# A change to a kernel

A Trainium2 kernel in raw Bass. Each change is traced through the code before it is run; then its result is given, and at the end why.

## The inputs

From the reference program:

~~~python
D_MODEL = 1024
BATCH = 1
SEQ = 256
DEPTH = 1
HEAD_DIM = 64
ROPE_THETA = 500000.0
LN_EPS = 1e-5
NSA_HEADS = 8
NSA_KV_HEADS = 2
CMP_LEN = 32
CMP_STRIDE = 16
CMP_HIDDEN = 128
SEL_BLOCK = 64
SEL_COUNT = 16
WINDOW = 512
NSA_Q_CHUNK = 64
FORCE_BONUS = 1e4
DSA_HEADS = 4
IDX_HEADS = 8
IDX_DIM = 32
DSA_TOPK_MAX = 256
DSA_Q_CHUNK = 128
MEM_HEADS = 4
MEM_LEN = 256
PEER_HEADS = 8
PEER_N_KEYS = 128
PEER_KEY_DIM = 256
PEER_TOPK = 16
PEER_CHUNK = 128
PEER_N_EXPERTS = PEER_N_KEYS * PEER_N_KEYS
DEEPNORM_ALPHA = (2.0 * DEPTH) ** 0.25
DEEPNORM_BETA = (8.0 * DEPTH) ** -0.25
IN_SPLITS = (
    NSA_HEADS * HEAD_DIM,
    6 * NSA_KV_HEADS * HEAD_DIM,
    3 * NSA_HEADS,
    DSA_HEADS * HEAD_DIM,
    2 * HEAD_DIM,
    IDX_HEADS * IDX_DIM,
    IDX_DIM,
    IDX_HEADS,
    MEM_HEADS * HEAD_DIM,
)
IN_WIDTH = sum(IN_SPLITS)
kernel_name = 'hybrid_nsa_dsa_mem_peer_deepnorm'
_drawn_inputs = setup_inputs
def setup_inputs(seed: int = 0) -> dict:
    key = jax.random.key(seed)
    ks = jax.random.split(key, 24)
    f32 = jnp.float32
    d = HEAD_DIM
    nrm = lambda k, shape, s: jax.random.normal(k, shape, f32) * s
    x = nrm(ks[0], (BATCH, SEQ, D_MODEL), 1.0)
    mem = nrm(ks[1], (BATCH, MEM_LEN, D_MODEL), 1.0)
    start = jax.random.randint(ks[2], (BATCH, 1), 0, 2048)
    positions = (start + jnp.arange(SEQ)[None, :]).astype(jnp.int32)
    half = PEER_KEY_DIM // 2
    return {
        'x': x,
        'mem': mem,
        'positions': positions,
        'w_in': nrm(ks[3], (DEPTH, D_MODEL, IN_WIDTH), D_MODEL ** -0.5),
        'nsa_pe_k': nrm(ks[4], (DEPTH, CMP_LEN, d), 0.1),
        'nsa_pe_v': nrm(ks[5], (DEPTH, CMP_LEN, d), 0.1),
        'nsa_cmp_w1_k': nrm(ks[6], (DEPTH, CMP_LEN * d, CMP_HIDDEN), (CMP_LEN * d) ** -0.5),
        'nsa_cmp_w2_k': nrm(ks[7], (DEPTH, CMP_HIDDEN, d), CMP_HIDDEN ** -0.5),
        'nsa_cmp_w1_v': nrm(ks[8], (DEPTH, CMP_LEN * d, CMP_HIDDEN), (CMP_LEN * d) ** -0.5),
        'nsa_cmp_w2_v': nrm(ks[9], (DEPTH, CMP_HIDDEN, d), CMP_HIDDEN ** -0.5),
        'w_mem_kv': nrm(ks[10], (DEPTH, D_MODEL, 2 * MEM_HEADS * d), D_MODEL ** -0.5),
        'w_out': nrm(ks[11], (DEPTH, D_MODEL, D_MODEL), D_MODEL ** -0.5 * DEEPNORM_BETA),
        'ln1_g': 1.0 + nrm(ks[12], (DEPTH, D_MODEL), 0.02),
        'ln1_b': nrm(ks[13], (DEPTH, D_MODEL), 0.02),
        'peer_w_query': nrm(ks[14], (DEPTH, D_MODEL, PEER_HEADS * PEER_KEY_DIM), D_MODEL ** -0.5),
        'peer_sub_keys_1': nrm(ks[15], (DEPTH, PEER_N_KEYS, half), half ** -0.5),
        'peer_sub_keys_2': nrm(ks[16], (DEPTH, PEER_N_KEYS, half), half ** -0.5),
        'peer_u': nrm(ks[17], (DEPTH, PEER_N_EXPERTS, D_MODEL), D_MODEL ** -0.5),
        'peer_v': nrm(ks[18], (DEPTH, PEER_N_EXPERTS, D_MODEL), DEEPNORM_BETA),
        'ln2_g': 1.0 + nrm(ks[19], (DEPTH, D_MODEL), 0.02),
        'ln2_b': nrm(ks[20], (DEPTH, D_MODEL), 0.02),
    }
def setup_inputs(seed=0):
    import zlib
    import numpy as np
    out = dict(_drawn_inputs(seed))
    spreads = {}
    factors = {'nsa_pe_k': 6.483, 'ln2_g': 2.842, 'ln2_b': 2.949}
    for name, (base, spread) in spreads.items():
        noise = np.random.default_rng([zlib.crc32(name.encode()), seed]).standard_normal(out[name].shape)
        drawn = base * np.exp(spread * noise) if base else spread * noise
        out[name] = jnp.asarray(drawn.astype(out[name].dtype))
    for name, factor in factors.items():
        out[name] = (out[name] * factor).astype(out[name].dtype)
    return out
~~~

## The kernel

This version passes the check below. Parts that the changes do not touch are left out, as marked.

~~~python
from contextlib import ExitStack
from itertools import chain
import numpy as np
import concourse.bass as bass
import concourse.mybir as mybir
F32 = mybir.dt.float32
F32R = mybir.dt.float32r
I32 = mybir.dt.int32
U32 = mybir.dt.uint32
ALU = mybir.AluOpType
ACT = mybir.ActivationFunctionType
AX_X = mybir.AxisListType.X
P = 128
D = 1024
S = 256
T = S // P
KD = D // P
# ... lines 18 to 20 left out
NC = (S - CMP_LEN) // CMP_STRIDE + 1
LP = CMP_LEN * HD // P
MEM = 256
TOPK_DSA = min(256, S // 4)
IDX_H, IDX_D = 8, 32
PH = 8
NK = 128
TK = 16
ALPHA = 2.0 ** 0.25
EPS = 1e-5
NEG = -1e38
TAKEN = -3e38
TWO_PI = (6.28125, 0.0019350051879882812, 2 * np.pi - 6.28125 - 0.0019350051879882812)
PI_IN = 3.1415925
N0 = 33
NROUTE = 29
NTURN = 30
FILL_AT = (54, 55, 57, 66, 68, 68, 76, 79, 79, 86, 89, 89, 97, 99, 99, 106, 109, 109, 119, 120, 120, 123, 124,
           124, 127, 128, 129, 130, 131,)
GN = S // 4
UR, UH = 5, 3
VR, VH = 8, 4
GB = 3
DVE_PAIR, ACT_PAIR = (0, 1), (2, 3)
POOL_FIRST = (2, 3)
ACT_HOT = ((0,), ())
POOL_LOW = range(5, 26, 3)
GROUP_AT = [N0 + g * (123 - N0) // 63 for g in range(GN)]
NT = 4
MAGIC = 1.5 * 2 ** 23
C_NQ, C_KC, C_KS, C_KW, C_DQ, C_KD = 0, 512, 640, 768, 896, 1152
C_IQ, C_IK = 1216, 1472
C_VC, C_VS, C_VW, C_VD, C_GATE, C_IW = 1504, 1632, 1760, 1888, 1952, 1976
C_ALL = 1984
# ... lines 55 to 93 left out
A_X = A_TT + SLOTS * S
A_PT = A_X + 1024
A_CX = A_PT + 1024
A_RT = A_CX + 1728
A_H = A_RT + 960
A_MQ = A_H + T * C_ALL
# ... lines 100 to 105 stand in the diff
RING = 7
A_XT1 = 16384
A_S1 = A_XT1 + 1024
A_EX = A_S1 + 2048
A_R = A_EX + 1024
A_EQ = A_R + 1472
A_END = A_EQ + PH * HK * (NLEAD + NCAND)
A_XT0 = A_WMQ
A_V = A_ALL - 1024
ALL4, PAIRS, EVEN, ODD = (0, 1, 2, 3), ((0, 1), (2, 3)), (0, 2), (1, 3)
UNITS = ([(0, kind, g, ALL4) for kind in ("sel", "win") for g in range(2)]
         + [(0, "dsa", 0, EVEN), (0, "dsa", 0, ODD)]
         + [(1, kind, g, hs) for kind in ("sel", "win") for hs in PAIRS for g in range(2)]
         + [(0, "mem", 0, EVEN), (0, "mem", 0, ODD)]
         + [(1, "dsa", 0, EVEN), (1, "dsa", 0, ODD), (1, "mem", 0, EVEN), (1, "mem", 0, ODD)])
NU = len(UNITS)
FIRST1 = 6
MEM0 = 14
DSA1 = 16
TURNS = ([("u", 0), ("u", 1), ("u", 2), ("u", 3), ("u", 4), ("u", 5), ("u", 6), ("u", 7),
# ... lines 126 to 132 stand in the diff
        def sb(name, shape, dt=F32):
            return ctx.enter_context(nc.sbuf_tensor(name, shape, dt))
        def sem(name):
            return ctx.enter_context(nc.semaphore(name))
# ... lines 137 to 140 left out
        lo = nc.alloc_sbuf_tensor_at("lo", [P, VR, 1024], F32R, offset=slab_at)
        hi = nc.alloc_sbuf_tensor_at("hi", [P, VH, 1024], F32R, offset=slab_at + 4 * 8320)
        hi_raw = slab[:, 8320:12416].rearrange("p (b n) -> p b n", b=VH)
        x1hl = nc.alloc_sbuf_tensor_at("x1hl", [P, KD, 2, S], F32R, offset=slab_at + 4 * 12416)
        xs_at = nc.sbuf_base
        xs = sb("xs", [P, T, D])
        ahl_at = nc.sbuf_base
        ahl_raw = sb("ahl_raw", [P, 1024])
        ahl = nc.alloc_sbuf_tensor_at("ahl", [P, 2, 2, S], F32R, offset=ahl_at)
        gel = sb("gel", [P, 2, S])
        hot2 = nc.alloc_sbuf_tensor_at("hot2", [P, 2, 4, P], F32R, offset=ahl_at)
        pair = nc.alloc_sbuf_tensor_at("pair", [P, 2, 4, 2, P], F32R, offset=slab_at + 4 * 4096)
# ... lines 153 to 157 left out
        ps = ctx.enter_context(nc.psum_tensor("ps", [P, 8, 512], F32))
        def ar(at, n):
            return arena[:, at:at + n]
# ... lines 161 to 164 left out
        def small(n):
            at[0] += n
            assert at[0] <= 8320 - 6144 - K_ALL
# ... lines 168 to 183 left out
        gcoef = small(16)
        pe_sb = small(2 * LP).rearrange("p (a l) -> p a l", a=2)
        assert at[0] <= 8320 - 6144 - K_ALL - 4 * S
# ... lines 187 to 193 stand in the diff
        w_t = ar(A_WIN, KD * C_ALL).rearrange("p (k n) -> p k n", k=KD)
        arena_at = slab_at - 4 * A_ALL
        w_lo = nc.alloc_sbuf_tensor_at("w_lo", [P, KD, C_ALL], F32R, offset=arena_at)
        w_hi = {1: nc.alloc_sbuf_tensor_at("w_hi1", [P, KD, 512], F32R, offset=slab_at),
                2: nc.alloc_sbuf_tensor_at("w_hi2", [P, KD, 512], F32R, offset=slab_at + 4 * 8320),
                3: nc.alloc_sbuf_tensor_at("w_hi3", [P, KD, CHUNKS[3][1]], F32R, offset=arena_at + 4 * A_MQ)}
        xT_hi = nc.alloc_sbuf_tensor_at("xT_hi", [P, KD, S], F32R, offset=slab_at + 4 * 4096)
# ... lines 201 to 206 stand in the diff
        rawf = slab[:, 0:4096]
        w_mk = rawf[:, 0:2048].rearrange("p (k n) -> p k n", k=KD)
        w_mv = rawf[:, 2048:4096].rearrange("p (k n) -> p k n", k=KD)
        oT = [rawf[:, 1024 * t:1024 * (t + 1)] for t in range(T)]
        sc = [(rawf[:, 2048:4096] if t == 0 else ar(A_S1, 2048)).rearrange("p (b n) -> p b n", b=2 * PH)
# ... lines 212 to 218 left out
        rt = ar(A_RT, 960)
        flat = ar(A_RT, 960).rearrange("p (a l g b) -> p a l g b", a=2, l=LP, g=2)
        TT = ar(A_TT, SLOTS * S).rearrange("p (s t) -> p s t", s=SLOTS)
        xb = [ar(A_X, 512), ar(A_X + 512, 512), ar(A_X2, 512)]
        PT = ar(A_PT, 1024).rearrange("p (b n) -> p b n", b=2)
        rl = [ar(A_PT, 1024).rearrange("p (i a s) -> p i a s", i=4, a=2),
              ar(A_RING + 5 * 1024, 2048).rearrange("p (i a s) -> p i a s", i=4, a=2)]
        ocs = [oh[:, 1 - t, :, :, :].rearrange("p a b c -> p (a b c)") for t in range(T)]
        ghk = ar(A_CX, 32)
        ghv = ar(A_CX + 32, 256).rearrange("p (g j b) -> p g j b", g=2, j=4)
        vbd = ar(A_CX + 288, 512).rearrange("p (g j n) -> p g j n", g=2, j=4)
        pc = ar(A_CX + 800, 120).rearrange("p (h b) -> p h b", h=8)
        pcp = ar(A_CX + 920, 256).rearrange("p (h b) -> p h b", h=8)
        pcT = ar(A_CX + 1176, 512).rearrange("p (t g s) -> p t g s", t=T, g=2)
# ... lines 233 to 235 left out
        x1T = [ar(A_XT0, 1024).rearrange("p (k t) -> p k t", k=KD), ar(A_XT1, 1024).rearrange("p (k t) -> p k t", k=KD)]
        V = ar(A_V, 512).rearrange("p (t b k) -> p t b k", t=T, b=2 * PH)
        IX = ar(A_V + 512, 512).bitcast(U32).rearrange("p (t b k) -> p t b k", t=T, b=2 * PH)
        IF = ar(A_R, 256).rearrange("p (b k) -> p b k", b=2 * PH)
        cand = ar(A_R + 256, PH * NCAND).rearrange("p (h c) -> p h c", h=PH)
        cande = ar(A_R + 656, PH * NCAND).rearrange("p (h c) -> p h c", h=PH)
        tv = ar(A_R + 1056, 128).rearrange("p (h k) -> p h k", h=PH)
        ti = ar(A_R + 1184, 128).bitcast(U32).rearrange("p (h k) -> p h k", h=PH)
        tf = ar(A_R + 1312, 128).rearrange("p (h k) -> p h k", h=PH)
        gs = ar(A_R + 1440, 16)
        ex = ar(A_EX, 768).rearrange("p (t a s) -> p t a s", t=T, a=3)
        te = ar(A_EX + 768, 256).rearrange("p (t h k) -> p t h k", t=T, h=PH)
        eq = [ar(A_EQ, PH * HK * NLEAD), ar(A_EQ + PH * HK * NLEAD, PH * HK * NCAND)]
        assert A_END <= A_WMQ
        G = arena[:, :].rearrange("p (c t) -> p c t", c=NK)
        ln2_sb = ar(0, 2048).rearrange("p (a n) -> p a n", a=2)
        a_tail = nc.alloc_sbuf_tensor_at("a_tail", [P, NT, 2, S], F32R, offset=slab_at - 4 * (A_ALL - 2048))
        bnst = ar(4096, T * 12).rearrange("p (t a n) -> p t a n", t=T, a=2)
        mean2 = ar(4096 + 12 * T, T * 2).rearrange("p (t n) -> p t n", t=T)
        l_const, l_pos, l_pe, l_x = sem("l_const"), sem("l_pos"), sem("l_pe"), sem("l_x")
        l_mT, l_wmk, l_wmv, l_wmq = (sem(n) for n in ("l_mT", "l_wmk", "l_wmv", "l_wmq"))
        l_w = [sem(f"l_wtok{n}") for n in range(len(CHUNKS))]
        l_first = [sem(f"l_first{k}") for k in range(KD // 2)]
        l_second = [sem(f"l_second{k}") for k in range(KD // 2)]
        l_w1, l_w2, l_wo, l_ln1 = sem("l_w1"), sem("l_w2"), sem("l_wo"), sem("l_ln1")
        l_ring = [sem(f"l_ring{b}") for b in range(RING)]
        l_sk, l_ln2 = sem("l_sk"), sem("l_ln2")
        warm_zero = sem("warm_zero")
        pe_proj, h_saved = sem("pe_proj"), sem("h_saved")
        x_hi, x_lo, wt_hi, wt_lo = sem("x_hi"), sem("x_lo"), sem("wt_hi"), sem("wt_lo")
        pe_memp, mem_saved = sem("pe_memp"), sem("mem_saved")
# ... lines 267 to 277 left out
        pe_pT, pT_saved, pe_pv = sem("pe_pT"), sem("pT_saved"), sem("pe_pv")
        nsa_scaled, pair_scaled, pe_mix = sem("nsa_scaled"), sem("pair_scaled"), sem("pe_mix")
        var1, root1 = sem("var1"), sem("root1")
# ... lines 281 to 286 stand in the diff
        pool_first, pool_hot = sem("pool_first"), sem("pool_hot")
        act_dist = sem("act_dist")
# ... lines 289 to 305 left out
        def last_of(t, k):
            return max(u for u in range(NU) if UNITS[u][0] == t and UNITS[u][1] == k)
        def nth(*event):
            return TURNS.index(event)
        def gate_banks(g):
            return slice(2 + 2 * (g % GB), 4 + 2 * (g % GB))
        def gated_by(c):
            return 4 * sum(at_ <= c for at_ in GROUP_AT)
# ... lines 314 to 316 left out
        def u_rest_of(c):
            b = c % UR
            return lo[:, b, :] if b < 4 else hi[:, 3, :]
        def pool_lows(c):
            return sum(b <= c for b in POOL_LOW)
        def v_slot(c):
            return (c + 4) % VR
        def v_hi_slot(c):
            return (3, 2, 0, 1)[c % VH]
        block = ctx.enter_context(nc.Block())
        @block.sync
        def _(sp):
            for k in range(0, KD, 2):
                sp.dma_start(xT_sb[:, k:k + 2, :], xT[:, k:k + 2, :]).then_inc(l_first[k // 2], 16)
                sp.dma_start(w_t[:, k:k + 2, 0:512], w_tok[:, k:k + 2, 0:512]).then_inc(l_first[k // 2], 16)
            for k in range(0, KD, 2):
                sp.dma_start(w_t[:, k:k + 2, 512:1024], w_tok[:, k:k + 2, 512:1024]).then_inc(l_second[k // 2], 16)
            for n, (c0, w) in list(enumerate(CHUNKS))[2:]:
                sp.dma_start(w_t[:, :, c0:c0 + w], w_tok[:, :, c0:c0 + w]).then_inc(l_w[n], 16)
            sp.dma_start(memT_sb, memT).then_inc(l_mT, 16)
            sp.wait_ge(pe_proj, T * len(CHUNKS) - 2)
            sp.dma_start(w_mk, w_memk).then_inc(l_wmk, 16)
            sp.dma_start(w_mv, w_memv).then_inc(l_wmv, 16)
            sp.wait_ge(pe_proj, T * len(CHUNKS) - 1)
            sp.dma_start(w1[:, 0], w1k).then_inc(l_w1, 16)
            sp.dma_start(w1[:, 1], w1v).then_inc(l_w1, 16)
            sp.wait_ge(pe_proj, T * len(CHUNKS))
# ... lines 344 to 353 stand in the diff
                sp.dma_start(u_raw(c), uT[c]).then_inc(u_in[c % UR], 16)
            for j in range(RING - 2):
                load_query(j)
            sp.wait_ge(pe_hid, 2)
            sp.dma_start(ln_sb, ln1.partition_broadcast(P)).then_inc(l_ln1, 16)
            sp.wait_ge(idx_read, 16)
            for j in range(RING - 2, RING):
# ... lines 361 to 379 stand in the diff
                if c == 0:
                    sp.wait_ge(pe_g, GN)
                elif c == 2:
                    sp.wait_ge(pre_gated, GN)
                elif 4 <= c < VR:
                    sp.wait_ge(pe_h, (NK - 2, NK - 1, NK, NK - 4)[c - 4])
                elif c >= VR:
                    sp.wait_ge(pe_y, c - VR + 1)
                sp.dma_start(raw[:, v_slot(c), :], pv[c]).then_inc(v_in[c % VR], 16)
            for t in range(T):
                for half in range(2):
                    cs = slice(half * 512, (half + 1) * 512)
                    sp.wait_ge(y_ready, 2 * t + half + 1)
                    sp.dma_start(out[t * P:(t + 1) * P, cs], xs[:, t, cs]).then_inc(stored, 16)
            sp.wait_ge(stored, 32 * T)
        @block.gpsimd
        def _(pool):
# ... lines 397 to 401 left out
            pool.dma_start(subk_sb, subk).then_inc(l_sk, 16)
            def onehots(g):
# ... lines 404 to 407 left out
                    if q == POOL_FIRST[-1]:
                        ins.then_inc(pool_first, 1)
# ... lines 410 to 415 stand in the diff
                                        ).then_inc(u_lo_pool, 1)
            pool.wait_ge(table_ready, 1)
            for g in range(GN):
# ... lines 419 to 422 left out
        def _(pe):
            def mm(o, lhsT, rhs, start, stop):
                return nc.tensor.matmul(o, lhsT, rhs, start=start, stop=stop, skip_group_check=True)
            def advance(work, n):
                for _ in range(n):
                    next(work, None)
            def project_first():
                for k in range(KD):
                    if k % 2 == 0:
                        pe.wait_ge(l_first[k // 2], 32)
                    for t in range(T):
                        last = mm(ps[:, 4 + t, :], xT_sb[:, k, t * P:(t + 1) * P], w_t[:, k, 0:512], k == 0, k == KD - 1)
                        if k == KD - 1:
                            last.then_inc(pe_proj, 1)
            def project(i0, i1):
                for i in range(i0, i1):
# ... lines 439 to 447 left out
                    for k in range(KD):
# ... lines 449 to 451 left out
                        ts = slice(t * P, (t + 1) * P)
                        products = ((xT_hi[:, k, ts], w_hi[n][:, k, :]), (xT_lo[:, k, ts], w_hi[n][:, k, :]),
                                    (xT_hi[:, k, ts], w_lo[:, k, c0:c0 + w]))
                        for m, ops in enumerate(products):
                            last = mm(ps[:, 4 + i % 2, 0:w], *ops, k == 0 and m == 0, k == KD - 1 and m == 2)
# ... lines 457 to 594 left out
            def turn(u):
# ... lines 596 to 598 left out
                pe.wait_ge(pT_saved, nth("u", u))
                for b in range(n):
                    last = nc.tensor.transpose(ps[:, 2, b * P:(b + 1) * P], xb[u % 3][:, b * P:(b + 1) * P], ident)
                last.then_inc(pe_pT, 1)
            def outputs(u):
                t, k, g, heads = UNITS[u]
                nb = width(t, k) // P
                pe.wait_ge(pT_saved, nth("u", u) + 1)
# ... lines 607 to 612 left out
                for i, j in enumerate(heads):
                    for b in range(nb):
                        if k == "sel":
                            v = h[:, b, C_VS + g * HD:C_VS + (g + 1) * HD]
                        elif k == "win":
                            v = h[:, b, C_VW + g * HD:C_VW + (g + 1) * HD]
                        elif k == "dsa":
# ... lines 620 to 624 left out
                        else:
                            c0 = (0 if k == "dsa" else S) + j * HD
# ... lines 627 to 629 left out
                        last = mm(o, PT[:, u % 2, n * P:(n + 1) * P], v, first, True)
                last.then_inc(pe_pv, 1)
            def turn_out(t, part):
                if part == 0:
# ... lines 634 to 636 left out
                pe.wait_ge(pT_saved, nth("o", t, part))
                for i in range(4):
                    last = nc.tensor.transpose(ps[:, 2, i * P:(i + 1) * P],
                                               ocs[t][:, (4 * part + i) * P:(4 * part + i + 1) * P], ident)
                last.then_inc(pe_pT, 1)
            def mix(t):
# ... lines 643 to 646 left out
                else:
                    pe.wait_ge(exp_done, NU)
                for part in parts:
                    pe.wait_ge(pT_saved, nth("o", t, part) + 1)
                    for half in range(2):
                        for k in range(4 * part, 4 * part + 4):
                            first, final = (part, k % 4) == (parts[0], 0), (part, k % 4) == (parts[1], 3)
                            last = mm(ps[:, 4 * (1 - t) + half, :], oT[t][:, k * P:(k + 1) * P],
# ... lines 655 to 658 left out
            def turn_x1(t):
# ... lines 660 to 662 left out
                pe.wait_ge(pT_saved, nth("x", t, 0))
                for part in range(2):
                    for i in range(4):
# ... lines 666 to 692 stand in the diff
            project_first()
            for _ in project(2, DONE[0]):
                pass
# ... lines 696 to 801 left out
            advance(mix1, 8)
            turn_out(1, 1)
# ... lines 804 to 814 stand in the diff
                else:
                    pe.wait_ge(u_lo, c + 1 - pool_lows(c))
                if c >= 2:
                    pe.wait_ge(gelu_done, c - 1)
                for k in range(KD):
                    ks = slice(k * P, (k + 1) * P)
                    ws = ((hi[:, c % UH, ks], 0), (hi[:, c % UH, ks], 1), (u_rest_of(c)[:, ks], 0))
                    for m, (w, part) in enumerate(ws):
                        last = mm(ps[:, c % 2, 0:S], w, x1hl[:, k, part, :], k == 0 and m == 0,
# ... lines 824 to 831 left out
            def gates(g):
# ... lines 833 to 838 left out
                for q in range(4):
                    last = mm(banks[:, q // 2, (q % 2) * S:(q % 2 + 1) * S], hot2[:, g % 2, q, :],
                              pair[:, g % 2, q, :, :].rearrange("p a n -> p (a n)"), q % 2 == 0, True)
                last.then_inc(pe_g, 1)
            pe.wait_ge(x1_split, 4)
            for c in range(NK):
                if c == NTURN:
                    turn_routes()
                for g in range(GN):
                    if GROUP_AT[g] == c:
                        gates(g)
                expert_in(c)
            def expert_out(c):
# ... lines 852 to 854 left out
                for t in range(T):
                    for m, (part, v) in enumerate(((0, vh), (0, vl), (1, vh))):
                        for half in range(2):
                            last = mm(ps[:, 4 + 2 * t + half, :], ahl[:, c % 2, part, t * P:(t + 1) * P],
                                      v[:, half * 512:(half + 1) * 512], c == 0 and m == 0, c == NK - 1 and m == 2)
                last.then_inc(pe_y, 1)
            pe.wait_ge(pre_gated, GN)
            for c in range(NK - NT):
                expert_out(c)
            for t, halves in ((0, (0, 1)), (1, (0,)), (1, (1,))):
                for c in range(NK - NT, NK):
# ... lines 866 to 868 left out
                    for m, (part, v) in enumerate(((0, vh), (0, vl), (1, vh))):
                        for half in halves:
                            last = mm(ps[:, 4 + 2 * t + half, :], at_[:, part, :], v[:, half * 512:(half + 1) * 512],
# ... lines 872 to 874 left out
        def _(act):
# ... lines 876 to 878 left out
            def save_projection(t, n):
# ... lines 880 to 882 left out
                nc.scalar.copy(h[:, t, c0:c0 + w], ps[:, 4 + i % 2, 0:w]).then_inc(h_saved, 1)
# ... lines 884 to 887 left out
            def save_memory(m):
                act.wait_ge(pe_memp, m + 1)
                nc.scalar.copy(mq[:, MEM_PART[m], m % 2, :], ps[:, 4 + m % 2, 0:S]).then_inc(mem_saved, 1)
            def save_tokens(t, q):
                act.wait_ge(pe_tr, t * 4 + q + 1)
                v = ps[:, q if t == 0 else 3, :].rearrange("p (s n) -> p s n", s=4)
                if q < 3:
                    nc.scalar.copy(TT[:, 4 * q:4 * q + 4, t * P:(t + 1) * P], v).then_inc(tr_saved, 1)
                else:
                    nc.scalar.copy(TT[0:64, 12:16, t * P:(t + 1) * P], v[0:64])
                    if t == 0:
                        nc.scalar.copy(TT[64:128, 12:16, 0:P - 1], v[64:128, :, 1:P]).then_inc(tr_saved, 1)
                    else:
                        nc.scalar.copy(TT[64:128, 12:16, P - 1:2 * P - 1], v[64:128]).then_inc(tr_saved, 1)
# ... lines 902 to 918 left out
            def save_cmp(t):
                act.wait_ge(pe_cT, t + 1)
                nc.scalar.copy(pcT[:, t, :, :], ps[:, 3, 256:512].rearrange("p (g s) -> p g s", g=2)
# ... lines 922 to 932 left out
            def save_turn(u):
                t, k, g, heads = UNITS[u]
                n = len(heads) * width(t, k)
                act.wait_ge(pe_pT, nth("u", u) + 1)
                if u >= 2:
                    act.wait_ge(pe_pv, u - 1)
                nc.scalar.copy(PT[:, u % 2, 0:n], ps[:, 2, 0:n]).then_inc(pT_saved, 1)
            def save_out_turn(t, part):
                act.wait_ge(pe_pT, nth("o", t, part) + 1)
                nc.scalar.copy(oT[t][:, part * 512:(part + 1) * 512], ps[:, 2, :]).then_inc(pT_saved, 1)
# ... lines 943 to 945 left out
            def save_x1_turn(t):
                for part in range(2):
# ... lines 948 to 963 stand in the diff
                    act.wait_ge(pe_h, c - UH + 1)
                nc.scalar.copy(hi[:, c % UH, :], u_raw(c)).then_inc(u_hi, 1)
            def split_tokens(t):
# ... lines 967 to 969 left out
                ts = slice(t * P, (t + 1) * P)
                nc.scalar.copy(xT_hi[:, :, ts], xT_sb[:, :, ts]).then_inc(x_hi, 1)
            def split_chunk(n):
# ... lines 973 to 975 left out
                for k in range(0, KD, 2):
                    if n == 1:
                        act.wait_ge(l_second[k // 2], 16)
                    nc.scalar.copy(w_hi[n][:, k:k + 2, :], w_t[:, k:k + 2, c0:c0 + w]).then_inc(wt_hi, 1)
# ... lines 980 to 1058 left out
            save_cmp(1)
            save_turn(19)
            save_out_turn(1, 0)
# ... lines 1062 to 1076 stand in the diff
                if n:
                    if c >= N0 + 2:
                        act.wait_ge(gated, c - N0 - 1)
                    ins = nc.scalar.activation(gel[:, c % 2, 0:n], ps[:, c % 2, 0:n], ACT.Gelu)
                if n < S:
                    ins = nc.scalar.activation(arena[:, c * S + n:(c + 1) * S], ps[:, c % 2, n:S], ACT.Gelu)
# ... lines 1083 to 1087 left out
            def save_routes():
                for t in range(T):
                    act.wait_ge(pe_rT, t + 1)
                    nc.scalar.copy(tbl[:, t * P:(t + 1) * P, 0:3].rearrange("p t a -> p a t"),
                                   ps[:, 2 + t, 0:3 * P].rearrange("p (a n) -> p a n", a=3)).then_inc(rT_saved, 1)
            def pairs(g):
# ... lines 1094 to 1098 left out
                before = sum(len(ACT_HOT[i % len(ACT_HOT)]) for i in range(g))
# ... lines 1100 to 1105 left out
                for n, (o, code) in enumerate(hots):
                    act.wait_ge(act_dist, before + n + 1)
                    nc.scalar.activation(o, o.bitcast(F32), ACT.Relu, scale=-1.0, bias=1.0)
                for n, q in enumerate(ACT_PAIR):
# ... lines 1110 to 1113 left out
            def save_low(g):
# ... lines 1115 to 1117 left out
                nc.scalar.copy(low[:, g % 2], ps[:, gate_banks(g), :].rearrange("p b (q a c) -> p a c (b q)", q=2, a=2)[:, 0]
                               ).then_inc(low_saved, 1)
            def v_split(c):
# ... lines 1121 to 1125 left out
                nc.scalar.copy(hi[:, v_hi_slot(c), :], raw[:, v_slot(c), :]).then_inc(v_hi, 1)
            for c in range(NK):
                gelu(c)
                if c + UH == NROUTE - 1:
                    route_exp()
                if c == NTURN - 1:
                    save_routes()
                if c == NTURN:
                    pairs(0)
                for g in range(GN):
                    if GROUP_AT[g] == c + 1:
                        save_low(g)
                for g in range(1, GN):
# ... lines 1139 to 1152 left out
        def _(dve):
# ... lines 1154 to 1193 left out
            def rest_tokens(t):
                dve.wait_ge(x_hi, t + 1)
                ts = slice(t * P, (t + 1) * P)
                v.tensor_tensor(xT_lo[:, :, ts], xT_sb[:, :, ts], xT_hi[:, :, ts].bitcast(F32), ALU.subtract).then_inc(x_lo, 1)
            def rest_chunk(n):
                c0, w = CHUNKS[n]
                for k in range(0, KD, 2):
                    dve.wait_ge(wt_hi, 4 * (n - 1) + k // 2 + 1)
                    v.tensor_tensor(w_lo[:, k:k + 2, c0:c0 + w], w_t[:, k:k + 2, c0:c0 + w],
                                    w_hi[n][:, k:k + 2, :].bitcast(F32), ALU.subtract).then_inc(wt_lo, 1)
# ... lines 1204 to 1315 left out
            def maxima(u):
# ... lines 1317 to 1319 left out
                if u >= 3:
                    dve.wait_ge(pe_pT, nth("u", u - 3) + 1)
# ... lines 1322 to 1324 left out
                else:
                    bias = dbias[:, t, 0:w] if k == "dsa" else kc[:, K_TRI + S - w:K_TRI + S]
# ... lines 1327 to 1332 left out
            def weights(t, k):
                dve.wait_ge(exp_done, last_of(t, k) + 1)
                c = {"sel": slice(0, 8), "win": slice(8, 16), "mem": slice(16, 24)}[k]
# ... lines 1336 to 1340 left out
            def scale_selected(t):
                dve.wait_ge(pe_pv, last_of(t, "sel") + 1)
# ... lines 1343 to 1347 left out
            def add_window(t):
                dve.wait_ge(pe_pv, last_of(t, "win") + 1)
                dve.wait_ge(nsa_scaled, 2 * t + 1)
                for hh in range(8):
                    cs = slice(hh * HD, (hh + 1) * HD)
# ... lines 1353 to 1360 left out
            def scale_pair(t):
                dve.wait_ge(pe_pv, last_of(t, "mem") + 1)
# ... lines 1363 to 1365 left out
            def norm_sum(t):
                for half in range(2):
                    cs = slice(half * 512, (half + 1) * 512)
# ... lines 1369 to 1375 left out
            def norm_centre(t):
                dve.wait_ge(var1, t + 1)
                for half in range(2):
                    cs = slice(half * 512, (half + 1) * 512)
                    did(v.scalar_tensor_tensor(out=xs[:, t, cs], in0=xs[:, t, cs], scalar=mean1[:, t, 0:1],
                                               in1=ln_sb[:, 0, cs], op0=ALU.subtract, op1=ALU.mult))
            def norm_scale(t):
# ... lines 1383 to 1385 left out
                for half in range(2):
                    cs = slice(half * 512, (half + 1) * 512)
# ... lines 1388 to 1399 stand in the diff
                    c = filled[0]
                    if c not in POOL_LOW:
                        dve.wait_ge(u_hi, c + 1)
                        v.tensor_tensor(u_rest_of(c), u_raw(c), hi[:, c % UH, :].bitcast(F32), ALU.subtract).then_inc(u_lo, 1)
                    filled[0] += 1
            steps = [0]
            def pace():
                steps[0] += 1
                while filled[0] < NROUTE and FILL_AT[filled[0]] == steps[0]:
                    fill()
            def top16(jobs):
                for o in (0, 8):
                    for vals, _, s in jobs:
# ... lines 1413 to 1418 left out
                    if o == 0:
                        settle()
                        for vals, _, s in jobs:
                            did(v.match_replace(s, vals[:, 0:8], s, TAKEN))
# ... lines 1423 to 1429 stand in the diff
            index_sum(0)
            maxima(0)
# ... lines 1432 to 1494 left out
            norm_scale(0)
            dve.wait_ge(l_x, 32)
# ... lines 1497 to 1504 stand in the diff
                settle()
                i1 = IF.rearrange("p (h a) k -> p h a k", a=2)[:, :, 0, :]
# ... lines 1507 to 1511 left out
                for r0, r, c0, c1, at0 in RUNS:
                    c = c1 - c0
                    sl = slice(at0, at0 + r * c)
                    for o, a1, a2 in ((cand, v1, v2), (cande, i1, i2)):
                        did(v.tensor_tensor(o[:, :, sl].rearrange("p h (r c) -> p h r c", r=r),
                                            a1[:, :, r0:r0 + r].unsqueeze(3).to_broadcast([P, PH, r, c]),
                                            a2[:, :, c0:c1].unsqueeze(2).to_broadcast([P, PH, r, c]), ALU.add))
                    pace()
                settle()
                top16([(tv[:, hh, :], ti[:, hh, :], cand[:, hh, :]) for hh in range(PH)])
                v.tensor_tensor(te[:, t], tv, tv[:, :, 0:1].to_broadcast([P, PH, TK]), ALU.subtract).then_inc(g_shift, 1)
                did(v.tensor_copy(tf, ti))
                settle()
                for part, h0, h1 in ((0, 0, PH), (1, 0, PH // 2), (1, PH // 2, PH)):
                    nh, n = h1 - h0, NCAND if part else NLEAD
                    eqh = eq[part][:, h0 * HK * n:h1 * HK * n].rearrange("p (h k c) -> p h k c", h=nh, k=HK)
                    tfp = tf[:, h0:h1, part * HK:(part + 1) * HK]
# ... lines 1529 to 1544 left out
                did(v.tensor_scalar(ex[:, t, 0, :], ex[:, t, 0, :], -MAGIC, None, ALU.add))
                settle()
                did(v.scalar_tensor_tensor(out=ex[:, t, 1, :], in0=ex[:, t, 0, :], scalar=-float(NK), in1=tfl,
# ... lines 1548 to 1560 stand in the diff
                dve.wait_ge(g_exp, t + 1)
                did(v.tensor_reduce(gs[:, 0:PH], te[:, t], AX_X, ALU.add))
                settle()
                did(v.reciprocal(gs[:, PH:2 * PH], gs[:, 0:PH]))
                settle()
                v.tensor_tensor(ex[:, t, 2, :].rearrange("p (h k) -> p h k", h=PH), te[:, t],
                                gs[:, PH:2 * PH].unsqueeze(2).to_broadcast([P, PH, TK]), ALU.mult
                                ).then_inc(route_ready, 1)
            def tables():
# ... lines 1570 to 1572 left out
                v.tensor_tensor(tbl[:, :, 2], tbl[:, :, 2], tbl[:, :, 3], ALU.subtract).then_inc(table_ready, 1)
                dve.wait_ge(table_ready, 1)
            def onehots(g):
                if g >= 2:
                    dve.wait_ge(pe_g, g - 1)
                for q in DVE_PAIR:
                    for part in range(2):
                        ins = v.tensor_scalar(pair[:, g % 2, q, part, :], iota, tbl[:, 4 * g + q, 0:1],
                                              tbl[:, 4 * g + q, 2 + part:3 + part], ALU.is_equal, ALU.mult)
                ins.then_inc(dve_hot, 1)
            def gate_group(g):
                k = GROUP_AT[g]
# ... lines 1585 to 1593 left out
            def block_gate(c):
# ... lines 1595 to 1597 left out
                a = arena[:, c * S:c * S + n]
                v.tensor_tensor(a, gel[:, c % 2, 0:n], a, ALU.mult).then_inc(gated, 1)
            assert filled[0] == NROUTE and steps[0] >= FILL_AT[-1]
            while filled[0] < N0 - 1:
# ... lines 1602 to 1606 left out
            assert filled[0] == N0 + 1
            def v_rest(c):
                dve.wait_ge(v_hi, c + 1)
                v.tensor_tensor(lo[:, v_slot(c), :], raw[:, v_slot(c), :], hi[:, v_hi_slot(c), :].bitcast(F32),
                                ALU.subtract).then_inc(v_lo, 1)
            def a_split(c):
                if c == 0:
                    dve.wait_ge(pre_gated, GN)
                if c >= N0:
                    dve.wait_ge(gated, c - N0 + 1)
                if 2 <= c < NK - NT:
                    dve.wait_ge(pe_y, c - 1)
                a = arena[:, c * S:(c + 1) * S]
# ... lines 1620 to 1622 left out
                v.tensor_tensor(o[:, 1, :], a, o[:, 0, :].bitcast(F32), ALU.subtract).then_inc(a_lo, 1)
# ... lines 1624 to 1663 left out
def kernel(**inputs):
# ... lines 1665 to 1677 left out
    wq = a["peer_w_query"][0]
# ... lines 1679 to 1703 left out
~~~

## The check

Each version is built for the chip and then run in the instruction-level simulator with its race detector on. The run must end, and the outputs must be finite and agree with the reference within bounds. A version can fail by a data race, a semaphore race, a deadlock, NaN or inf, wrong values, a read of memory that it has not written, or a refusal by the build. The simulator fills memory that was never written with NaN and refuses most reads of bytes that still belong to an earlier tile.

## Change 1, to the kernel above

~~~diff
--- before.py
+++ after.py
@@ -100,6 +100,13 @@
 A_WMQ = A_MQ + 1536
 MEM_PART = (1, 1, 0, 0, 2, 2)
 A_ALL = 32768
+A_WQH = A_H
+ALONE = 5
+WQH = 3
+assert A_WQH + WQH * D <= A_MQ
+STEPS = ([(0, j) for j in range(ALONE)] + [(T, j) for j in range(ALONE, 2 * PH)]
+         + [(1, j) for j in range(ALONE)])
+SCORED = [(t, j) for who, j in STEPS for t in range(T) if who in (t, T)]
 assert A_WMQ + KD * 256 == A_ALL
 A_WOUT = 0
 A_RING = KD * D
@@ -126,7 +133,7 @@
           ("u", 8), ("u", 9), ("u", 10), ("u", 11), ("u", 12), ("u", 13), ("u", 14), ("u", 15),
           ("o", 0, 0), ("o", 0, 1), ("u", 16), ("u", 17), ("u", 18), ("u", 19), ("o", 1, 0), ("o", 1, 1)]
          + [("x", 0, 0), ("x", 0, 1), ("x", 1, 0), ("x", 1, 1)])
-FIRST_HI = (22, 23, 26)
+FIRST_HI = (18, 19, 21)
 def peer_layer_kernel(nc, x, xT, memT, positions, w_tok, w_memq, w_memk, w_memv, w1k, w1v, w2k, w2v, peT,
                       w_out, ln1, wq, subk, uT, pv, ln2, consts, out):
     with ExitStack() as ctx:
@@ -187,7 +194,7 @@
         tbl = slab[:, 8320 - 4 * S:8320].rearrange("p (t a) -> p t a", a=4)
         w2k_sb = gel[:, 1, 0:P]
         w2v_sb = gel[:, 1, P:P + HD]
-        qT = gel[:, 0, :].rearrange("p (b t) -> p b t", b=2)
+        qT = gel
         subk_sb = slab[:, 8320 - 2 * P:8320].rearrange("p (a n) -> p a n", a=2)
         low = slab[:, 6144 + P:6144 + P + 8 * P].rearrange("p (b c q) -> p b c q", b=2, q=4)
         dup = ahl_raw[:, 0:768]
@@ -201,6 +208,8 @@
         xT_lo = nc.alloc_sbuf_tensor_at("xT_lo", [P, KD, S], F32R, offset=xs_at)
         w_mq = ar(A_WMQ, KD * 256).rearrange("p (k n) -> p k n", k=KD)
         w_o = ar(A_WOUT, KD * D).rearrange("p (k n) -> p k n", k=KD)
+        ring_lo = nc.alloc_sbuf_tensor_at("ring_lo", [P, RING, 1024], F32R, offset=arena_at + 4 * A_RING)
+        wq_hi = nc.alloc_sbuf_tensor_at("wq_hi", [P, WQH, 1024], F32R, offset=arena_at + 4 * A_WQH)
         ring = ar(A_RING, RING * 1024).rearrange("p (b n) -> p b n", b=RING)
         h = ar(A_H, T * C_ALL).rearrange("p (t n) -> p t n", t=T)
         mq = ar(A_MQ, 1536).rearrange("p (a b s) -> p a b s", a=3, b=2)
@@ -281,6 +290,7 @@
         x1_ready, x1_split = sem("x1_ready"), sem("x1_split")
         pe_q, q_saved, pe_sk, sk_saved = sem("pe_q"), sem("q_saved"), sem("pe_sk"), sem("sk_saved")
         topped = sem("topped")
+        q_hi, q_lo, x1_kept = sem("q_hi"), sem("q_lo"), sem("x1_kept")
         g_shift, g_exp, route_ready = sem("g_shift"), sem("g_exp"), sem("route_ready")
         pe_rT, rT_saved = sem("pe_rT"), sem("rT_saved")
         table_ready = sem("table_ready")
@@ -344,10 +354,10 @@
             sp.dma_start(w_mq, w_memq).then_inc(l_wmq, 16)
             sp.dma_start(xs[:, 0, :], x[:, 0, :]).then_inc(l_x, 16)
             sp.dma_start(w_o, w_out).then_inc(l_wo, 16)
-            def load_query(j):
-                if j >= RING:
-                    sp.wait_ge(pe_q, j - RING + 1)
-                sp.dma_start(ring[:, j % RING, :], wq[j % (2 * PH)]).then_inc(l_ring[j % RING], 16)
+            def load_query(n):
+                if n >= RING:
+                    sp.wait_ge(pe_q, n - RING + 1)
+                sp.dma_start(ring[:, n % RING, :], wq[STEPS[n][1]]).then_inc(l_ring[n % RING], 16)
             def load_u(c):
                 if c >= UR:
                     sp.wait_ge(pe_h, c - UR + 1)
@@ -361,19 +371,17 @@
                 load_query(j)
             sp.wait_ge(neg_ready, last_of(1, "dsa") + 1)
             sp.dma_start(xs[:, 1, :], x[:, 1, :]).then_inc(l_x, 16)
-            for j in range(RING, 22):
-                load_query(j)
+            for n in range(RING, len(STEPS) - 4):
+                load_query(n)
             sp.wait_ge(pe_mix, 2 * T)
             sp.wait_ge(x1_ready, 2)
             for c in (0, 1, 4):
                 load_u(c)
-            for j in range(22, 28):
-                load_query(j)
+            for n in range(len(STEPS) - 4, len(STEPS)):
+                load_query(n)
             sp.wait_ge(topped, 1)
             for c in (2, 3):
                 load_u(c)
-            for j in range(28, 4 * PH):
-                load_query(j)
             for c in range(UR, NK):
                 load_u(c)
             for c in range(NK):
@@ -410,6 +418,10 @@
                 for q in [q for q in range(4) if q not in ACT_HOT[g % len(ACT_HOT)]]:
                     ins = nc.gpsimd.tensor_scalar(hot2[:, g % 2, q, :], iota, tbl[:, 4 * g + q, 1:2], None, ALU.is_equal)
                 ins.then_inc(pool_hot, 1)
+            for n in range(ALONE, 2 * PH):
+                pool.wait_ge(q_hi, n - ALONE + 1)
+                nc.gpsimd.tensor_tensor(ring_lo[:, n % RING, :], ring[:, n % RING, :],
+                                        wq_hi[:, n % WQH, :].bitcast(F32), ALU.subtract).then_inc(q_lo, 1)
             for c in POOL_LOW:
                 pool.wait_ge(u_hi, c + 1)
                 nc.gpsimd.tensor_tensor(u_rest_of(c), u_raw(c), hi[:, c % UH, :].bitcast(F32), ALU.subtract
@@ -666,27 +678,41 @@
                         last = nc.tensor.transpose(ps[:, 6 + part, i * P:(i + 1) * P],
                                                    xs[:, t, (4 * part + i) * P:(4 * part + i + 1) * P], ident)
                     last.then_inc(pe_pT, 1)
-            def subkey_scores(j):
-                pe.wait_ge(q_saved, j + 1)
-                if j >= 1:
-                    pe.wait_ge(sk_saved, j)
-                mm(ps[:, 3, 0:P], qT[:, j % 2, :], subk_sb[:, j % 2, :], True, True).then_inc(pe_sk, 1)
-            def query(j):
-                t = j // (2 * PH)
-                if j == 0:
+            def subkey_scores(n):
+                who, j = STEPS[n]
+                pe.wait_ge(q_saved, n + 1)
+                if n >= 1:
+                    pe.wait_ge(sk_saved, sum(2 if w == T else 1 for w, _ in STEPS[:n]))
+                for i in range(2 if who == T else 1):
+                    last = mm(ps[:, 3, i * P:(i + 1) * P], qT[:, n % 2, i * P:(i + 1) * P], subk_sb[:, j % 2, :], True, True)
+                last.then_inc(pe_sk, 1)
+            def query(n):
+                who, j = STEPS[n]
+                if n == 0:
                     pe.wait_ge(l_sk, 16)
                     pe.wait_ge(cmp_added, T)
-                if j % (2 * PH) == 0:
-                    pe.wait_ge(pT_saved, nth("x", t, 1) + 1)
-                pe.wait_ge(l_ring[j % RING], (j // RING + 1) * 16)
-                if j >= 2:
-                    pe.wait_ge(q_saved, j - 1)
+                    pe.wait_ge(pT_saved, nth("x", 0, 1) + 1)
+                if n == ALONE:
+                    pe.wait_ge(x1_split, 2 * T)
+                if n == 2 * PH:
+                    pe.wait_ge(x1_kept, 2)
+                pe.wait_ge(l_ring[n % RING], (n // RING + 1) * 16)
+                if who == T:
+                    pe.wait_ge(q_lo, n - ALONE + 1)
+                if n >= 2:
+                    pe.wait_ge(q_saved, n - 1)
+                w, w_high, w_low = ring[:, n % RING, :], wq_hi[:, n % WQH, :], ring_lo[:, n % RING, :]
                 for k in range(KD):
-                    last = mm(ps[:, 4 + j % 2, 0:P], ring[:, j % RING, k * P:(k + 1) * P], x1T[t][:, k, :],
-                              k == 0, k == KD - 1)
+                    ks = slice(k * P, (k + 1) * P)
+                    if who < T:
+                        last = mm(ps[:, 4 + n % 2, 0:P], w[:, ks], x1T[who][:, k, :], k == 0, k == KD - 1)
+                    else:
+                        for m, (a, part) in enumerate(((w_high, 0), (w_high, 1), (w_low, 0))):
+                            last = mm(ps[:, 4 + n % 2, 0:S], a[:, ks], x1hl[:, k, part, :], k == 0 and m == 0,
+                                      k == KD - 1 and m == 2)
                 last.then_inc(pe_q, 1)
-                if j >= 1:
-                    subkey_scores(j - 1)
+                if n >= 1:
+                    subkey_scores(n - 1)
             pe.wait_ge(warm_zero, 1)
             for _ in range(3):
                 mm(ps[:, 6, :], xb[0][:, 0:P], xb[0], True, True)
@@ -804,11 +830,11 @@
             advance(mix1, 4)
             turn_x1(0)
             advance(mix1, 4)
-            for j in range(4 * PH):
-                if j == 2 * PH - 2:
+            for n in range(len(STEPS)):
+                if n == ALONE:
                     turn_x1(1)
-                query(j)
-            subkey_scores(4 * PH - 1)
+                query(n)
+            subkey_scores(len(STEPS) - 1)
             def expert_in(c):
                 if c in POOL_LOW:
                     pe.wait_ge(u_lo_pool, pool_lows(c))
@@ -948,16 +974,36 @@
                     act.wait_ge(pe_pT, nth("x", t, part) + 1)
                     nc.scalar.copy(x1T[t][:, 4 * part:4 * part + 4, :],
                                    ps[:, 6 + part, :].rearrange("p (k n) -> p k n", k=4)).then_inc(pT_saved, 1)
-            def save_scores(j):
-                act.wait_ge(pe_sk, j + 1)
-                nc.scalar.copy(sc[j // (2 * PH)][:, j % (2 * PH), :], ps[:, 3, 0:P]).then_inc(sk_saved, 1)
-            def save_query(j):
-                act.wait_ge(pe_q, j + 1)
-                if j >= 2:
-                    act.wait_ge(pe_sk, j - 1)
-                nc.scalar.copy(qT[:, j % 2, :], ps[:, 4 + j % 2, 0:P]).then_inc(q_saved, 1)
-                if j >= 1:
-                    save_scores(j - 1)
+            def high_x1():
+                for part in range(2):
+                    act.wait_ge(pe_pT, nth("x", 1, part) + 1)
+                    nc.scalar.copy(x1hl[:, 4 * part:4 * part + 4, 0, P:S],
+                                   ps[:, 6 + part, :].rearrange("p (k n) -> p k n", k=4)).then_inc(pT_saved, 1)
+            def keep_x1():
+                for part in range(2):
+                    act.wait_ge(x1_split, 3 + part)
+                    nc.scalar.copy(x1T[1][:, 4 * part:4 * part + 4, :],
+                                   ps[:, 6 + part, :].rearrange("p (k n) -> p k n", k=4)).then_inc(x1_kept, 1)
+            def split_query(n):
+                act.wait_ge(l_ring[n % RING], (n // RING + 1) * 16)
+                if n == ALONE:
+                    act.wait_ge(pe_pv, NU)
+                if n >= ALONE + WQH:
+                    act.wait_ge(pe_q, n - WQH + 1)
+                nc.scalar.copy(wq_hi[:, n % WQH, :], ring[:, n % RING, :]).then_inc(q_hi, 1)
+            def save_scores(n):
+                who, j = STEPS[n]
+                act.wait_ge(pe_sk, n + 1)
+                for i, t in enumerate((0, 1) if who == T else (who,)):
+                    nc.scalar.copy(sc[t][:, j, :], ps[:, 3, i * P:(i + 1) * P]).then_inc(sk_saved, 1)
+            def save_query(n):
+                act.wait_ge(pe_q, n + 1)
+                if n >= 2:
+                    act.wait_ge(pe_sk, n - 1)
+                w = S if STEPS[n][0] == T else P
+                nc.scalar.copy(qT[:, n % 2, 0:w], ps[:, 4 + n % 2, 0:w]).then_inc(q_saved, 1)
+                if n >= 1:
+                    save_scores(n - 1)
             def u_split(c):
                 act.wait_ge(u_in[c % UR], (c // UR + 1) * 16)
                 if c >= UH:
@@ -1062,15 +1108,22 @@
             save_out_turn(1, 1)
             root(0)
             save_x1_turn(0)
-            for j in range(4 * PH):
-                if j == 2:
+            for n in range(ALONE, ALONE + WQH):
+                split_query(n)
+            for n in range(len(STEPS)):
+                if n in FIRST_HI:
+                    u_split(FIRST_HI.index(n))
+                save_query(n)
+                if n == 2:
                     root(1)
-                if j == 2 * PH - 2:
-                    save_x1_turn(1)
-                if j in FIRST_HI:
-                    u_split(FIRST_HI.index(j))
-                save_query(j)
-            save_scores(4 * PH - 1)
+                if n == ALONE - 1:
+                    high_x1()
+                    keep_x1()
+                if ALONE + WQH <= n + WQH < 2 * PH:
+                    split_query(n + WQH)
+            save_scores(len(STEPS) - 1)
+            if len(STEPS) in FIRST_HI:
+                u_split(2)
             def gelu(c):
                 act.wait_ge(pe_h, c + 1)
                 n = gated_by(c)
@@ -1388,12 +1441,18 @@
                     ins = v.scalar_tensor_tensor(out=xs[:, t, cs], in0=xs[:, t, cs], scalar=lnst[:, t, 5:6],
                                                  in1=ln_sb[:, 1, cs], op0=ALU.mult, op1=ALU.add)
                 ins.then_inc(x1_ready, 1)
-            def split_x1(t):
-                dve.wait_ge(pT_saved, nth("x", t, 1) + 1)
-                a = x1hl[:, :, :, t * P:(t + 1) * P]
-                v.tensor_copy(a[:, :, 0, :], x1T[t]).then_inc(x1_split, 1)
-                dve.wait_ge(x1_split, 2 * t + 1)
-                v.tensor_tensor(a[:, :, 1, :], x1T[t], a[:, :, 0, :].bitcast(F32), ALU.subtract).then_inc(x1_split, 1)
+            def split_x1():
+                dve.wait_ge(pT_saved, nth("x", 0, 1) + 1)
+                a = x1hl[:, :, :, 0:P]
+                v.tensor_copy(a[:, :, 0, :], x1T[0]).then_inc(x1_split, 1)
+                dve.wait_ge(x1_split, 1)
+                v.tensor_tensor(a[:, :, 1, :], x1T[0], a[:, :, 0, :].bitcast(F32), ALU.subtract).then_inc(x1_split, 1)
+            def low_x1():
+                for part in range(2):
+                    ks = slice(4 * part, 4 * part + 4)
+                    dve.wait_ge(pT_saved, nth("x", 1, part) + 1)
+                    v.tensor_tensor(x1hl[:, ks, 1, P:S], ps[:, 6 + part, :].rearrange("p (k n) -> p k n", k=4),
+                                    x1hl[:, ks, 0, P:S].bitcast(F32), ALU.subtract).then_inc(x1_split, 1)
             filled = [0]
             def fill(n=1):
                 for _ in range(n):
@@ -1423,7 +1482,7 @@
                         pace()
                     settle()
             def subkey_tops(t, b):
-                dve.wait_ge(sk_saved, 2 * PH * t + b + 2)
+                dve.wait_ge(sk_saved, max(SCORED.index((t, i)) for i in (b, b + 1)) + 1)
                 top16([(V[:, t, i, :], IX[:, t, i, :], sc[t][:, i, :]) for i in (b, b + 1)])
             dve.wait_ge(trig, 2)
             rope(0)
@@ -1497,8 +1556,9 @@
             norm_sum(1)
             norm_centre(1)
             norm_scale(1)
-            split_x1(0)
-            for b in range(0, 10, 2):
+            split_x1()
+            low_x1()
+            for b in range(0, ALONE, 2):
                 subkey_tops(0, b)
             def route(t):
                 did(v.tensor_copy(IF, IX[:, t, :, :]))
@@ -1548,13 +1608,14 @@
                                            op0=ALU.mult, op1=ALU.add))
                 pace()
                 settle()
-            for b in range(10, 2 * PH, 2):
+            for b in range(ALONE + ALONE % 2, 2 * PH, 2):
                 subkey_tops(0, b)
-            split_x1(1)
+                if b + 2 < 2 * PH:
+                    subkey_tops(1, b)
             settle()
             v.tensor_scalar(lnst[:, 0, 6:7], lnst[:, 0, 7:8], 0.0, None, ALU.add).then_inc(topped, 1)
             route(0)
-            for b in range(0, 2 * PH, 2):
+            for b in (2 * PH - 2, *range(0, ALONE, 2)):
                 subkey_tops(1, b)
             route(1)
             for t in range(T):
~~~

### Trace

1. The diff in order.
- New names A_WQH=A_H, ALONE=5, WQH=3, plus STEPS and SCORED. FIRST_HI moves to (18, 19, 21).
- qT widens to all of `gel`. `ring_lo` aliases `ring`; `wq_hi` lies over `h`.
- New semaphores q_hi, q_lo, x1_kept.
- SP loads 21 query tiles instead of 32, with the last four before `topped`.
- Pool subtracts for steps 5..15.
- PE queries become 5 single, 11 double and 5 single, in banks 4/5 and 3.
- ACT gains high_x1, keep_x1 and split_query.
- DVE gains low_x1 and a new order of `subkey_tops`. FILL_AT is not altered.

2. STEPS: n=0..4 is (0,0..4), n=5..15 is (2,5..15), n=16..20 is (1,0..4), 21 in all. SCORED has 5+22+5=32 entries. `sk_saved` is raised once or twice per step, so the PE wait at n=6 is 5+2=7, which covers both copies of step 5. Bank 3 is free at each rewrite. The two matmuls at columns 0:128 and 128:256 each use start=True; neither accumulates, so clearing the bits costs nothing.

3. Space: A_WMQ=32768-2048=30720, A_MQ=29184, A_H=29184-3968=25216. `wq_hi` fills 25216..28288, below 29184. Does it destroy `h` too soon? `outputs` reads V columns of `h` on PE, and `split_query(5)` waits `pe_pv` >= NU=20. ACT has also passed `save_out_turn(1, 1)` and `save_x1_turn(0)` by then. The DVE readers of `h` stand in omitted lines, so nothing more is claimed.

4. Ring. Slot 5: load 5, then `split_query(5)` waits `l_ring[5]` >= 16 and raises q_hi to 1; Pool subtracts in place and raises q_lo to 1; PE waits q_lo >= 1; load 12 waits `pe_q` >= 6. Middle trip n=8: slot 1, hi slot 2, ACT waits `pe_q` >= 6, which is step 5's end. Last T step n=15: slot 1, `l_ring[1]` >= 48 after loads 1, 8, 15. Load 20 waits `pe_q` >= 14. Each load follows the last reader through this chain, so no two DMAs in flight share a semaphore.

5. Can ACT stall at split_query(7) before any save_query? It needs load 7, which waits `pe_q` >= 1. query(0) needs only x1T[0], l_sk, cmp_added and slot 0, so PE gets there without ACT.

6. The x1 handover: PE issues turn_x1(1) before query(5). ACT, after save_query(4), copies banks 6 and 7 into `x1hl` part 0. DVE low_x1 waits each `pT_saved`, reads bank 6 and then 7, and raises x1_split to 3 and 4; keep_x1 waits 3 and 4. ACT and DVE therefore never hold one bank together, which the Trainium skill's PSUM page requires even for two reads. PE's query(5) waits 4 and query(16) waits x1_kept 2. The VectorE subtract has one PSUM input, which is legal.

7. qT at n=1 now writes `gel[:, 1, 0:128]`, once w2k_sb. PE passed `cmp_added` before query(0), and matmuls complete in program order, so `pe_q` 2 covers those readers.

8. eq scratch could reach into `wq_hi`. route(0) runs after subkey_tops(0, 14), which waits `sk_saved` >= 26; that needs pe_q 16, so every reader of `wq_hi` has finished.

9. DVE order and `topped`. Before, eight `subkey_tops` calls (five, then three) preceded `topped`. Now b=0,2,4 gives three; b=6..14 gives five for t=0 and four for t=1 (b=14 excluded): 12 calls. Each calls top16, which contains `pace()`. Once steps[0] reaches FILL_AT[i], `pace` runs `fill()` with c=i.

10. What do the early fills need? c=0 (step 54) waits u_hi 1, given at ACT n=18; c=1 (step 55) waits 2, given at n=19. Loads 0, 1 and 4 precede `topped`, so both can be met. c=2 (step 57) is not in POOL_LOW and executes `dve.wait_ge(u_hi, 3)`. u_hi 3 comes from u_split(2), run after the loop since 21 == len(STEPS), and it waits `u_in[2]` >= 16. SP issues load_u(2) only after `sp.wait_ge(topped, 1)`. DVE raises `topped` only after the 12 calls. If step 57 falls within them, DVE waits for ACT, ACT for SP, and SP for DVE.

11. Paces per call, p: one `pace()` is printed in the `o == 0` branch; the others are in omitted lines 1413 to 1418. The printed numbers bound p. The passing code needs 8p < 57, so p <= 7. Its fills were laid out as 54,55,57, then 66,68,68, 76,79,79, 86,89,89, 97,99,99, 106,109,109. This repeats every ten steps from 66 to about 106, exactly where eight further calls of p=5 would lie (40 steps, two calls per ten).

12. Check of that reading: with p=5 the first eight calls end at step 40, route(0) fills 40 to 66 (26 steps), the next eight end at 106, and route(1) ends at 132. The assert `steps[0] >= FILL_AT[-1]` asks 131 and the table ends at 131. It fits closely. A p of 3 would need each route to hold about 42 steps, and the ten-step pattern would have no source. A p of 4 would put `topped` at 48 and be safe, but fits the pattern poorly.

13. With p=5 the new order reaches step 60 before `topped`. Step 57 falls in the twelfth call, the one for (0, 14), after (1, 12) ends at step 55. That call comes before the increment of `topped`. The total of 16 calls is unchanged, so the assert on counts stays silent.

14. Remaining places: Pool's new loop stands before POOL_LOW and depends only on q_hi. load_query(16) needs pe_q 10, which needs none of the later DVE work. Three F32R products replace fp32, the same scheme as `project`, dropping only the low-by-low term.

15. Weighing: data order and counts close for the ring, `x1hl`, qT and bank 3. The one fault found is the cycle DVE fill(2) → u_hi 3 → u_in[2] → `topped` → DVE. It holds on every schedule if p is 5 or more, which the fill table indicates though the deciding lines are not printed. The forecast is a deadlock.

Verdict before the run: it deadlocks (chance of passing: 30 in 100).

### Result

The version deadlocked.

~~~text
DeadlockException: Deadlock detected!
simulate(): machine quiescent with 27 timeline(s) still parked — deadlock:
  core 0 I-11136: parked on SemWait { wait: SyncWait { sync_type: semaphore, id: 214, ant_name: Some("u_hi"), wait_mode: sem_ge_imm, wait_value: Some(3), wait_reg: None }, receive_overhead_ns: 7 }
  core 0 I-138: parked on SemWait { wait: SyncWait { sync_type: semaphore, id: 183, ant_name: Some("topped"), wait_mode: sem_ge_imm, wait_value: Some(1), wait_reg: None }, receive_overhead_ns: 0 }
  core 0 I-2402: parked on SemWait { wait: SyncWait { sync_type: semaphore, id: 215, ant_name: Some("u_lo"), wait_mode: sem_ge_imm, wait_value: Some(3), wait_reg: None }, receive_overhead_ns: 12 }
  core 0 I-680: parked on SemWait { wait: SyncWait { sync_type: semaphore, id: 214, ant_name: Some("u_hi"), wait_mode: sem_ge_imm, wait_value: Some(6), wait_reg: None }, receive_overhead_ns: 35 }
[cut]
~~~

## Trying a fix

Step 10 found this cycle and steps 11 to 13 placed it. The cut message's `u_hi` 3, `topped` 1 and `u_lo` 3 are DVE's fill(2), SP's gate and PE's expert_in(2); `u_hi` 6 is Pool's first. Raising `topped` after the eight t=0 calls needs no assumed p.

~~~diff
--- before.py
+++ after.py
@@ -1611,8 +1611,8 @@
             for b in range(ALONE + ALONE % 2, 2 * PH, 2):
                 subkey_tops(0, b)
-                if b + 2 < 2 * PH:
-                    subkey_tops(1, b)
             settle()
             v.tensor_scalar(lnst[:, 0, 6:7], lnst[:, 0, 7:8], 0.0, None, ALU.add).then_inc(topped, 1)
+            for b in range(ALONE + ALONE % 2, 2 * PH - 2, 2):
+                subkey_tops(1, b)
             route(0)
             for b in (2 * PH - 2, *range(0, ALONE, 2)):
~~~

Eight calls now precede `topped`, as in the passing kernel, so step 57 comes after it for every p that kernel allowed. Four t=1 calls still run before route(0), and the total stays sixteen. SP can load tile 2, ACT can finish its query loop without DVE, and `u_hi` reaches 3. Later fills falling earlier relative to the routes, left-out lifetimes and the three-product scores remain unproven risks that the deadlock may have hidden. Chance of passing: 80 in 100.

The patched version passed the check.

The pass confirms that raising `topped` before the four t=1 calls breaks the cycle; it was not run on a chip. It cures the fault, giving up the interleaving of t=0 and t=1 calls before `topped`. The third entry of `FILL_AT` is another place to mend. "ACT can finish its query loop without DVE" is false as written: `keep_x1` waits on `x1_split`, which DVE's `low_x1` raises earlier.

## Why change 1 failed

A step-table entry that waits on something released by a later increment of the same engine can never be met; the code alone decides it. Before the change, eight `subkey_tops` calls ended ahead of entry 57, and nothing else protected it. The Trainium skill's hang guide names unsatisfiable semaphore waits as a cause of hangs, so a chip would hang too (not run).

The trace in hindsight. The forecast was right, by the true cause. Steps 9, 10 and 13 decided it. One slip, harmless: step 11 says the fills repeat "every ten steps from 66"; the groups start at 66, 76, 86, 97 and 106, gaps of 10, 10, 11 and 9. The other counts hold: 32 entries in `SCORED`, 7 at n=6, 48 for `l_ring[1]`, 26 for (0, 14).

Steps 11 to 13 inferred five paces per call from the table, since lines of `top16` are left out. If no left-out line calls `pace()` ahead of these calls, the deadlock settles at least five (12p >= 57), and the kernel before allows at most seven. The patched version works for that whole range, so its pass does not narrow it. The deadlock also shows that all queries got through, as PE is parked in the expert loop, so step 5's doubt is closed. Step 3 left DVE readers of `h` open; the patched version's pass shows no race there in the simulator.

To carry over. When a change reorders work that advances a hand-made step table, recount the steps before each semaphore increment, and check that no table entry reached before the increment waits on something that only the increment releases.
